# Gathered-row slots moved into the routing phase (three per block instead of two), and the routing store split into four pieces and deferred by one block

A Trainium2 kernel in raw Bass, reviewed for correctness before it was run.

## The reference

~~~python
import math
import jax, jax.numpy as jnp
from jax import lax
import numpy as np
D_MODEL = 1024
BATCH = 1
SEQ = 512
DEPTH = 2
MLA_HEADS = 8
Q_LORA = 384
KV_LORA = 256
QK_NOPE = 64
QK_ROPE = 32
QK_HEAD = QK_NOPE + QK_ROPE
V_HEAD = 64
MLA_WIDTH = MLA_HEADS * V_HEAD
ROPE_BASE = 10000.0
Q_BLOCK = 128
POOL_WINDOWS = (2, 4, 8, 16)
POOL_GROUPS = len(POOL_WINDOWS)
POOL_WIDTH = 512
POOL_GC = POOL_WIDTH // POOL_GROUPS
N_BRANCHES = 2
IN_SPLITS = (Q_LORA, KV_LORA, QK_ROPE, POOL_WIDTH, N_BRANCHES * D_MODEL)
IN_WIDTH = sum(IN_SPLITS)
PEER_HEADS = 8
N_KEYS = 128
N_EXPERTS = N_KEYS * N_KEYS
PEER_KEY_DIM = 256
PEER_HALF = PEER_KEY_DIM // 2
PEER_TOPK = 16
PEER_CHUNK = 128
RMS_EPS = 1e-6
kernel_name = "hybrid_mla_pool_peer_encoder"
def rms_norm(x, g):
    xf = x.astype(jnp.float32)
    y = xf * lax.rsqrt(jnp.mean(xf * xf, axis=-1, keepdims=True) + RMS_EPS)
    return (y * g.astype(jnp.float32)).astype(x.dtype)
def rope_cos_sin(positions):
    inv = ROPE_BASE ** (-jnp.arange(0, QK_ROPE, 2, dtype=jnp.float32) / QK_ROPE)
    ang = positions.astype(jnp.float32)[..., None] * inv
    return jnp.cos(ang), jnp.sin(ang)
def apply_rope(x, cos, sin):
    cos = cos.astype(x.dtype)
    sin = sin.astype(x.dtype)
    x1, x2 = jnp.split(x, 2, axis=-1)
    return jnp.concatenate([x1 * cos - x2 * sin, x1 * sin + x2 * cos], axis=-1)
def block_attention(q, k, v):
    B, S, H, Dh = q.shape
    nb = S // Q_BLOCK
    scale = 1.0 / math.sqrt(Dh)
    qb = q.reshape(B, nb, Q_BLOCK, H, Dh).transpose(1, 0, 2, 3, 4)
    def one(qblk):
        s = jnp.einsum('bqhd,bkhd->bhqk', qblk, k).astype(jnp.float32) * scale
        p = jax.nn.softmax(s, axis=-1).astype(v.dtype)
        return jnp.einsum('bhqk,bkhd->bqhd', p, v)
    o = lax.map(one, qb)
    return o.transpose(1, 0, 2, 3, 4).reshape(B, S, H * V_HEAD)
def mla_branch(c_q, c_kv, k_pe, cos, sin, q_lora_g, kv_lora_g, w_uq, w_ukv, q_head_g, k_head_g, w_o):
    B, S, _ = c_q.shape
    q = (rms_norm(c_q, q_lora_g) @ w_uq).reshape(B, S, MLA_HEADS, QK_HEAD)
    q_nope, q_pe = q[..., :QK_NOPE], q[..., QK_NOPE:]
    q_pe = apply_rope(q_pe, cos[:, :, None, :], sin[:, :, None, :])
    kv = (rms_norm(c_kv, kv_lora_g) @ w_ukv).reshape(B, S, MLA_HEADS, QK_NOPE + V_HEAD)
    k_nope, v = kv[..., :QK_NOPE], kv[..., QK_NOPE:]
    k_pe = apply_rope(k_pe, cos, sin)
    k_pe = jnp.broadcast_to(k_pe[:, :, None, :], (B, S, MLA_HEADS, QK_ROPE))
    q = rms_norm(jnp.concatenate([q_nope, q_pe], axis=-1), q_head_g)
    k = rms_norm(jnp.concatenate([k_nope, k_pe], axis=-1), k_head_g)
    o = block_attention(q, k, v)
    return o @ w_o
def pool_branch(p, pool_w, pool_scale, w_pool_out):
    B, S, _ = p.shape
    pf = p.reshape(B, S, POOL_GROUPS, POOL_GC).astype(jnp.float32)
    cs = jnp.concatenate([jnp.zeros((B, 1, POOL_GROUPS, POOL_GC), jnp.float32),
                          jnp.cumsum(pf, axis=1)], axis=1)
    half = jnp.array(POOL_WINDOWS, dtype=jnp.int32) // 2
    t = jnp.arange(S, dtype=jnp.int32)[:, None]
    lo = jnp.clip(t - half[None, :], 0, S)
    hi = jnp.clip(t + half[None, :], 0, S)
    gidx = jnp.arange(POOL_GROUPS, dtype=jnp.int32)[None, :]
    win_sum = cs[:, hi, gidx] - cs[:, lo, gidx]
    count = (hi - lo).astype(jnp.float32)[None, :, :, None]
    mixed = (win_sum / count - pf).astype(p.dtype)
    y = jnp.einsum('bsgc,gcd->bsgd', mixed, pool_w).reshape(B, S, POOL_WIDTH) * pool_scale
    return y @ w_pool_out
def peer_ffn(xn, wq, sub_keys, expert_u, expert_v):
    B, S, D = xn.shape
    xc = xn.reshape((B * S) // PEER_CHUNK, PEER_CHUNK, D)
    K = PEER_TOPK
    def one(x):
        C = x.shape[0]
        q = (x @ wq).reshape(C, PEER_HEADS, 2, PEER_HALF)
        s = jnp.einsum('chpk,hpnk->chpn', q, sub_keys).astype(jnp.float32)
        top_s, top_i = lax.top_k(s, K)
        cand = top_s[:, :, 0, :, None] + top_s[:, :, 1, None, :]
        best_s, best_j = lax.top_k(cand.reshape(C, PEER_HEADS, K * K), K)
        i1 = jnp.take_along_axis(top_i[:, :, 0], best_j // K, axis=-1)
        i2 = jnp.take_along_axis(top_i[:, :, 1], best_j % K, axis=-1)
        e = i1 * N_KEYS + i2
        g = jax.nn.softmax(best_s, axis=-1).astype(x.dtype)
        u = jnp.take(expert_u, e, axis=0)
        h = jax.nn.gelu(jnp.einsum('cd,chkd->chk', x, u))
        v = jnp.take(expert_v, e, axis=0)
        return jnp.einsum('chk,chkd->cd', g * h, v)
    return lax.map(one, xc).reshape(B, S, D)
def setup_inputs(seed: int = 0) -> dict:
    key = jax.random.key(seed)
    ks = jax.random.split(key, 24)
    f32 = jnp.float32
    def nrm(k, shape, scale):
        return jax.random.normal(k, shape, f32) * scale
    def gain(k, shape):
        return 1.0 + 0.1 * jax.random.normal(k, shape, f32)
    L = DEPTH
    x = jax.random.normal(ks[0], (BATCH, SEQ, D_MODEL), f32)
    offsets = jax.random.randint(ks[1], (BATCH, 1), 0, 4096, dtype=jnp.int32)
    positions = jnp.arange(SEQ, dtype=jnp.int32)[None, :] + offsets
    return {
        "x": x,
        "positions": positions,
        "norm1_g": gain(ks[2], (L, D_MODEL)),
        "w_in": nrm(ks[3], (L, D_MODEL, IN_WIDTH), D_MODEL ** -0.5),
        "q_lora_g": gain(ks[4], (L, Q_LORA)),
        "kv_lora_g": gain(ks[5], (L, KV_LORA)),
        "w_uq": nrm(ks[6], (L, Q_LORA, MLA_HEADS * QK_HEAD), Q_LORA ** -0.5),
        "w_ukv": nrm(ks[7], (L, KV_LORA, MLA_HEADS * (QK_NOPE + V_HEAD)), KV_LORA ** -0.5),
        "q_head_g": gain(ks[8], (L, QK_HEAD)),
        "k_head_g": gain(ks[9], (L, QK_HEAD)),
        "w_o_mla": nrm(ks[10], (L, MLA_WIDTH, D_MODEL), MLA_WIDTH ** -0.5),
        "pool_w": nrm(ks[11], (L, POOL_GROUPS, POOL_GC, POOL_GC), POOL_GC ** -0.5),
        "pool_scale": gain(ks[12], (L, POOL_WIDTH)),
        "w_pool_out": nrm(ks[13], (L, POOL_WIDTH, D_MODEL), POOL_WIDTH ** -0.5),
        "gate_bias": nrm(ks[14], (L, N_BRANCHES, D_MODEL), 0.1),
        "w_out": nrm(ks[15], (L, D_MODEL, D_MODEL), D_MODEL ** -0.5),
        "norm2_g": gain(ks[16], (L, D_MODEL)),
        "peer_wq": nrm(ks[17], (L, D_MODEL, PEER_HEADS * PEER_KEY_DIM), D_MODEL ** -0.5),
        "peer_keys": nrm(ks[18], (L, PEER_HEADS, 2, N_KEYS, PEER_HALF), PEER_HALF ** -0.5),
        "peer_u": nrm(ks[19], (L, N_EXPERTS, D_MODEL), D_MODEL ** -0.5),
        "peer_v": nrm(ks[20], (L, N_EXPERTS, D_MODEL), PEER_HEADS ** -0.5),
    }
def reference(x, positions, norm1_g, w_in, q_lora_g, kv_lora_g, w_uq, w_ukv, q_head_g, k_head_g,
              w_o_mla, pool_w, pool_scale, w_pool_out, gate_bias, w_out, norm2_g,
              peer_wq, peer_keys, peer_u, peer_v):
    B, S, D = x.shape
    cos, sin = rope_cos_sin(positions)
    cuts = list(np.cumsum(IN_SPLITS)[:-1])
    for l in range(DEPTH):
        xn = rms_norm(x, norm1_g[l])
        c_q, c_kv, k_pe, p, g_logits = jnp.split(xn @ w_in[l], cuts, axis=-1)
        a = mla_branch(c_q, c_kv, k_pe, cos, sin, q_lora_g[l], kv_lora_g[l], w_uq[l], w_ukv[l],
                       q_head_g[l], k_head_g[l], w_o_mla[l])
        b = pool_branch(p, pool_w[l], pool_scale[l], w_pool_out[l])
        gates = jax.nn.sigmoid((g_logits.reshape(B, S, N_BRANCHES, D) + gate_bias[l]).astype(jnp.float32)).astype(x.dtype)
        mix = gates[:, :, 0] * a + gates[:, :, 1] * b
        x = x + mix @ w_out[l]
        x = x + peer_ffn(rms_norm(x, norm2_g[l]), peer_wq[l], peer_keys[l], peer_u[l], peer_v[l])
    return x
_drawn_inputs = setup_inputs
def setup_inputs(seed=0):
    import zlib
    import numpy as np
    out = dict(_drawn_inputs(seed))
    spreads = {}
    factors = {}
    for name, (base, spread) in spreads.items():
        noise = np.random.default_rng([zlib.crc32(name.encode()), seed]).standard_normal(out[name].shape)
        drawn = base * np.exp(spread * noise) if base else spread * noise
        out[name] = __import__('jax').numpy.asarray(drawn.astype(out[name].dtype))
    for name, factor in factors.items():
        out[name] = (out[name] * factor).astype(out[name].dtype)
    return out
~~~

## The kernel before

This version passed the check below.

Parts that the change does not touch are left out, as marked.

~~~python
from contextlib import ExitStack
import numpy as np
import concourse.bass as bass
from concourse import mybir
ACT = mybir.ActivationFunctionType
ALU = mybir.AluOpType
AX = mybir.AxisListType.X
F32 = mybir.dt.float32
F32R = mybir.dt.float32r
U32 = mybir.dt.uint32
I32 = mybir.dt.int32
BF16 = mybir.dt.bfloat16
F16T = mybir.dt.float16
GATE_SCALE = 2.0 ** 15
P = 128
LAYERS = 2
SEQ = 512
D = 1024
TT = SEQ // P
KD = D // P
HEADS, NOPE, ROPE, VH = 8, 64, 32, 64
QK = NOPE + ROPE
HALF = ROPE // 2
Q_LORA, KV_LORA = 384, 256
QT_, KVT = Q_LORA // P, KV_LORA // P
GROUPS = 4
PAD = 8
NK = 128
TOPK = 16
CANDS = TOPK + (TOPK - 1) * TOPK // 2
PH = 8
EPS = 1e-6
J_C, J_P, J_KPE, J_UQ, J_UKV, J_POOL, J_WPO = 0, 5, 9, 10, 13, 15, 16
J_GATE, J_WO, J_WOUT, J_WQ, J_U = 20, 36, 40, 48, 64
JOBS = J_U + NK
FILLED = 76
FIRST = 34
FULL = (NK - FILLED) // 4
V_N1, V_N2, V_QG, V_KVG, V_PS, V_GB, V_QH, V_KH, V_ALL = 0, 8, 16, 19, 21, 25, 41, 42, 43
DT = TT - 1
SD = DT * P
TB = 48
NTB = SD // TB
QUAD = 4
RING = 3
EVERY = tuple(range(8))
AT_Q = (EVERY,) + (EVERY[:8],) * (FULL - 1) + ((1, 5), (1, 5), (1, 5))
LOW_AT = (0, 1, 2, 4, 5)
R_FILLS = 40
THREE = 3 * len(AT_Q[1])
STEPS = tuple(range(40 * s // 12, 40 * (s + 1) // 12) for s in range(12))
SLOTS = P
S_ROUTE, S_TURN = 16, 2
NORM_ORDER = ((DT,) + tuple(range(DT)), tuple(range(TT)))
NORM_BANK = (6, 4)
def first_slot(it):
    return S_ROUTE + S_TURN + sum(len(AT_Q[n]) for n in range(it))
EXPERTS = NK * NK
PER = dict(
# ... lines 60 to 62 left out
    taken_by_dve=10, latent_squared=5, latent_summed=1, latent_variance=1, latent_rms=1, kpe_taken=1,
    kpe_transposed=1, window_means=4, pool_product=4, pool_high=4, pool_low=4, qkv_product=8, qkv_taken=8,
    heads_variance=1, heads_rms=1, head_sliced=8, head_transposed=8, head_high=8, head_low=8,
    gate_applied=16, head_scores=32, head_max=32, head_exp=32, probs_transposed=32,
    probs_taken=32, head_output=8, head_stored=8, attn_transposed=4, attn_high=4, attn_low=4, mix_full=8,
    mix_high=8, key_scores=16, key_scores_taken=16, best_shifted=8, best_exp=1, choice_ready=1,
    choice_transposed=3, onehots_ready=48, routed=96, routing_taken=96, routing_stored0=64,
    routing_stored1=64, v_loaded0=1024, v_loaded1=1024, v_high=128, v_low=128, gelu_done=128, weighted=128,
    weighted_high=128, weighted_low=128, routing_loaded0=256, routing_loaded1=256, pair_done=64, output_done=2 * DT,
    residual_added=8 + 2 * TT, projected=8, gain_loaded=16, experts_listed=1, dotted=SLOTS, acted=SLOTS, scored=SLOTS,
    slot_done=SLOTS, rows_gathered0=16 * 43, rows_gathered1=16 * 43, rows_gathered2=16 * 42,
    gelu_stored0=304, gelu_stored1=304, gelu_stored2=304, gelu_stored3=304, gelu_loaded=256,
    late_loaded=48,
)
STARTS = dict(low_part=2, block_used=4, residual_added=7, weighted=4, v_low=2, head_stored=1, key_scores=2,
              key_scores_taken=2, routing_stored0=1, routing_stored1=1, pair_done=2, gelu_done=2, slot_done=3,
              routed=3, routing_taken=2, gate_applied=2)
def program(nc, x, pos, inv_freq, ident, edge, vecs, gains, stream, peer_keys, peer_u, peer_v, peer_rows, out):
    route = nc.dram_tensor("route_dram", [NTB, P, NK, TB], F32, kind="Internal").ap()
    gelus = nc.dram_tensor("gelu_dram", [FILLED, P, SD], F32, kind="Internal").ap()
    ctx = ExitStack()
    with ctx:
        def sb(name, shape, dt=F32):
            return ctx.enter_context(nc.sbuf_tensor(name, shape, dt))
        X = sb("X", [P, TT, D])
        XH = sb("XH", [P, KD, SEQ], F32R)
        XL = sb("XL", [P, KD, SEQ], F32R)
        RAW = sb("RAW", [P, 2, 1024])
        RH = sb("RH", [P, 4, 1024], F32R)
        RL = sb("RL", [P, 4, 1024], F32R)
        IDN = sb("IDN", [P, P])
        IOTA = sb("IOTA", [P, P])
        IOTA4 = sb("IOTA4", [P, TOPK, TT], BF16)
        IOTAB = sb("IOTAB", [P, P], F16T)
        ONES = sb("ONES", [P, 1])
        ROOT = sb("ROOT", [P, 1])
        EDGE = sb("EDGE", [P, GROUPS, 2, PAD])
        VEC = sb("VEC", [P, V_ALL])
        COS = sb("COS", [P, TT, HALF])
        SIN = sb("SIN", [P, TT, HALF])
        NRM = sb("NRM", [P, 3, TT])
        SUMS = sb("SUMS", [P, TT, 2])
        CN = sb("CN", [P, 3, 8])
        HGB = sb("HGB", [P, 2 * KD])
        GQS = sb("GQS", [P, 1])
        LBASE = sb("LBASE", [P, 1])
# ... lines 109 to 117 left out
        K = 1024
        CH = at("CH", 0, [P, 5, SEQ], F32R)
        CL = at("CL", 10 * K, [P, 5, SEQ], F32R)
        SQT = at("SQT", 0, [P, TT * HEADS, QK])
        ROT = at("ROT", 12 * K, [P, 4, TT * HEADS * HALF])
        PR = at("PR", 0, [P, TT, SEQ])
        PT = at("PT", 8 * K, [P, TT, SEQ])
        XS = at("XS", 40 * K, [P, TT, D])
        SQX = at("SQX", 96 * K, [P, TT, D])
        MIXH = at("MIXH", 20 * K, [P, GROUPS, SEQ], F32R)
        MIXL = at("MIXL", 28 * K, [P, GROUPS, SEQ], F32R)
        O = at("O", 20 * K, [P, TT, SEQ])
        QH = at("QH", 28 * K, [P, SEQ], F32R)
        KH = at("KH", 30 * K, [P, SEQ], F32R)
        QL = at("QL", 16 * K, [P, SEQ], F32R)
        KL = at("KL", 18 * K, [P, SEQ], F32R)
        GATE = at("GATE", 36 * K, [P, 2, SEQ])
        QSL = at("QSL", 32 * K, [P, TT, QK])
        KSL = at("KSL", 32 * K + 1536, [P, TT, QK])
        SMALL = at("SMALL", 35 * K, [P, 256])
        RQ = SMALL[:, 0:32].rearrange("p (t h) -> p t h", t=TT)
        RK = SMALL[:, 32:64].rearrange("p (t h) -> p t h", t=TT)
        NMX = SMALL[:, 64:68]
        RSM = SMALL[:, 68:72]
        RIN = SMALL[:, 72:76]
        KPS = SMALL[:, 76:80]
        SQQ = at("SQQ", 84 * K, [P, TT * HEADS, QK])
        ROTQ = at("ROTQ", 84 * K, [P, 4, TT * HEADS * HALF])
        SUMQ = at("SUMQ", 96 * K, [P, TT * HEADS])
        ROTC = at("ROTC", 52 * K, [P, 4, TT, HALF])
        PADDED = at("PADDED", 36 * K, [P, GROUPS, SEQ + 2 * PAD])
        WA = at("WA", 36 * K + 8448, [P, SEQ + 2 * PAD])
        WB = at("WB", 36 * K + 10560, [P, SEQ + 2 * PAD])
        KV = at("KV", 52 * K, [P, TT, D])
        YH = at("YH", 36 * K, [P, GROUPS, SEQ], F32R)
        YL = at("YL", 44 * K, [P, GROUPS, SEQ], F32R)
        OH = at("OH", 52 * K, [P, GROUPS, SEQ], F32R)
        OL = at("OL", 60 * K, [P, GROUPS, SEQ], F32R)
        SQC = at("SQC", 68 * K, [P, 5, SEQ])
        GAB = at("GAB", 68 * K, [P, 2 * KD, SEQ])
        Q = at("Q", 100 * K, [P, TT, HEADS, QK])
        T2 = at("T2", 100 * K, [P, 2, SEQ])
        KPE = at("KPE", 112 * K, [P, TT, ROPE])
        KPT = at("KPT", 114 * K, [P, SEQ])
        KEYS = at("KEYS", 0, [P, 2 * PH * NK])
        QF = at("QF", 8 * K, [P, 2, SEQ])
        SW = at("SW", 12 * K, [P, TT, NK])
        CAND = at("CAND", 14 * K, [P, TT, CANDS])
        CW = at("CW", 18 * K, [P, TT, CANDS])
        EQ = at("EQ", 22 * K, [P, 2, TOPK, TOPK, TT], BF16)
        EQS = at("EQS", 26 * K, [P, 2, TOPK, 8, TT], BF16)
# ... lines 169 to 173 left out
        JHL = at("JHL", 32 * K, [P, 2, TT, TOPK], U32)
        JF = at("JF", 32 * K + 512, [P, 2, TOPK, TT], BF16)
        J8 = at("J8", 42 * K, [P, TOPK, TT], BF16)
        BV = at("BV", 33 * K, [P, TT, P])
        GW = at("GW", 35 * K, [P, TT, P])
        BS = at("BS", 37 * K, [P, TT * PH])
        I12 = at("I12", 38 * K, [P, 2, TT, P])
        I1, I2 = I12[:, 0], I12[:, 1]
        STAGE = [at(f"STAGE{s}", 24 * K * s, [P, NK, TB]) for s in range(2)]
        KEYNO = at("KEYNO", 48 * K, [P, SD // 8, 2, 8, 2], F16T)
        PARTS = at("PARTS", 51 * K, [P, SD // 8, 2, 8, 2], F16T)
        REST = at("REST", 76 * K, [P, 2, SD])
        OAE = at("OAE", 68 * K, [P, 2, 2, 8, P], F16T)
        OB = at("OB", 56 * K, [P, 2, 2, 8, P], F16T)
        VRAW = at("VRAW", 0, [P, 2, D])
        VHI = at("VHI", 8 * K, [P, 4, D], F32R)
        VLO = at("VLO", 24 * K, [P, 4, D], F32R)
        GC = at("GC", 40 * K, [P, 2, NTB, QUAD, TB])
        GEL = at("GEL", 52 * K, [P, QUAD, SD])
        WF = at("WF", 58 * K, [P, 2, SD])
        WHI = at("WHI", 61 * K, [P, 4, SD], F32R)
        WLO = at("WLO", 67 * K, [P, 4, SD], F32R)
        GB = at("GB", 73 * K, [P, QUAD, SD])
        GS = at("GS", 79 * K, [P, 4, SD])
        LIST = at("LIST", 85 * K, [P, SLOTS], U32)
        NUMBER = at("NUMBER", 85 * K + 512, [P, SLOTS])
        GATES = at("GATES", 86 * K, [P, SLOTS])
        DOT = at("DOT", 86 * K + 512, [P, RING])
        ACTED = at("ACTED", 86 * K + 544, [P, RING])
        SHARE = at("SHARE", 86 * K + 576, [P, RING])
        XG = at("XG", 88 * K, [P, D])
        ROWS = at("ROWS", 92 * K, [P, RING, 2 * D])
        GAIN = at("GAIN", 112 * K, [P, D])
        PS = ctx.enter_context(nc.psum_tensor("PS", [P, 8, 512], F32))
        sems = {n: ctx.enter_context(nc.semaphore(n)) for n in PER}
        passed = ctx.enter_context(nc.semaphore("passed"))
        mix_low = ctx.enter_context(nc.semaphore("mix_low"))
        const_in = ctx.enter_context(nc.semaphore("const_in"))
        x_loaded = [ctx.enter_context(nc.semaphore(f"x_loaded{t}")) for t in range(TT)]
        iota_made = ctx.enter_context(nc.semaphore("iota_made"))
        trig_arg = ctx.enter_context(nc.semaphore("trig_arg"))
        trig_made = ctx.enter_context(nc.semaphore("trig_made"))
        stored = ctx.enter_context(nc.semaphore("stored"))
        S = type("Sems", (), sems)
# ... lines 218 to 223 left out
        def _(sp):
# ... lines 225 to 230 left out
            with sp.Fori(0, LAYERS) as l:
                def load_block(src, slot):
                    sp.dma_start(RAW[:, slot, :], src).then_inc(sems[f"block_loaded{slot}"], 16)
                sp.wait_ge(S.residual_added, count(l, "residual_added", 0))
                sp.dma_start(VEC[:], vecs[l]).then_inc(S.vectors_loaded, 16)
                with sp.Fori(0, J_WQ // 4) as i:
                    for k in range(4):
                        sp.wait_ge(S.low_part, count(l, "low_part", 4 * i + k - 1))
                        load_block(stream[l, 4 * i + k], k % 2)
                def load_query(n, q, slot):
                    sp.wait_ge(S.low_part, count(l, "low_part", n - 1))
                    load_block(stream[l, J_WQ + q], slot)
                def load_experts(n, c, slot):
                    sp.wait_ge(S.low_part, count(l, "low_part", n - 1))
                    load_block(peer_u[l, c], slot)
                def store_gelu(f, slot):
                    sp.wait_ge(S.gelu_done, count(l, "gelu_done", f + 1))
                    sp.dma_start(gelus[f], GS[:, slot, :]).then_inc(sems[f"gelu_stored{slot}"], 16)
                load_query(J_WQ, 0, 0)
                load_query(J_WQ + 1, 1, 1)
# ... lines 251 to 258 left out
                def query_and_experts(i, k):
                    n = 44 + 12 * i + 3 * k
                    load_query(n, 4 * i + k, 3 * k % 2)
                    for m in range(2):
                        f = 8 * i + 2 * k + m - 4
                        load_experts(n + 1 + m, f, (3 * k + 1 + m) % 2)
                        store_gelu(f - 4, (2 * k + m) % 4)
                with sp.Fori(1, 3) as i:
                    for k in range(4):
                        query_and_experts(i, k)
                for k in range(2):
                    query_and_experts(3, k)
                for k in range(2):
                    load_query(J_U + 22 + k, 14 + k, k)
                for f in range(24, FIRST):
                    load_experts(J_U + f, f, f % 2)
                    store_gelu(f - 4, f % 4)
                def store_routing(b, s):
                    sp.wait_ge(S.routing_taken, count(l, "routing_taken", 12 * b + 12))
                    sp.dma_start(route[b], STAGE[s][:]).then_inc(sems[f"routing_stored{s}"], 16)
                for k in range(4):
                    load_experts(J_U + FIRST + k, FIRST + k, k % 2)
                    store_gelu(FIRST + k - 4, (FIRST + k) % 4)
                with sp.Fori(0, 2) as i:
                    for r in range(4):
                        for k in range(5):
                            f = FIRST + 4 + 20 * i + 5 * r + k
                            slot = (FIRST + 5 * r + k) % 4
                            load_experts(J_U + f, f, slot % 2)
                            store_gelu(f - 4, slot)
                        store_routing(4 * i + r, r % 2)
                def load_filled(it):
                    sp.wait_ge(S.weighted, count(l, "weighted", 8 * it - 4))
                    sp.dma_start(GC[:, 0].rearrange("p b i t -> p b (i t)"),
                                 route.rearrange("b p (g i) t -> p g b (i t)", i=QUAD)[:, 2 * it]).then_inc(S.routing_loaded0, 16)
                    sp.dma_start(GB[:], gelus.rearrange("(g i) p t -> p g i t", i=QUAD)[:, it]).then_inc(S.gelu_loaded, 16)
                def load_new(it):
                    sp.wait_ge(S.weighted, count(l, "weighted", 8 * it))
                    sp.dma_start(GC[:, 1].rearrange("p b i t -> p b (i t)"),
                                 route.rearrange("b p (g i) t -> p g b (i t)", i=QUAD)[:, 2 * it + 1]).then_inc(
                                     S.routing_loaded1, 16)
                def load_late(it):
                    sp.dma_start(GEL[:], gelus.rearrange("(g i) p t -> p g i t", i=QUAD)[:, 16 + it - FULL]).then_inc(
                        S.late_loaded, 16)
                def load_hidden(it, m):
                    load_experts(J_U + FILLED + 4 * it + m, FILLED + 4 * it + m, m % 2)
                def position(it, q):
                    sp.wait_ge(S.v_low, count(l, "v_low", 8 * it + q - 1))
                    sp.dma_start(VRAW[:, q % 2, :], peer_v[l, 8 * it + q]).then_inc(sems[f"v_loaded{q % 2}"], 16)
                def positions(it, hidden1, hidden2, late=False, last=False, begun=False):
                    for q in range(8):
# ... lines 310 to 319 left out
                        if q == 5:
                            if not last:
                                load_filled(it + 1)
                            if hidden2:
                                load_hidden(it + 2, 0)
                                load_hidden(it + 2, 1)
                def load_next(n):
                    load_experts(J_U + FILLED + n, FILLED + n, n % 2)
                def load_gelus_of_first():
                    for s in range(4):
                        sp.wait_ge(sems[f"gelu_stored{s}"], count(l, f"gelu_stored{s}", 16))
                        apart(sp)
                    sp.dma_start(GB[:], gelus.rearrange("(g i) p t -> p g i t", i=QUAD)[:, 0]).then_inc(S.gelu_loaded, 16)
                def routing_kept():
                    for s in range(2):
                        sp.wait_ge(sems[f"routing_stored{s}"], count(l, f"routing_stored{s}", 64))
                        apart(sp)
                def load_routing_of_first():
                    sp.dma_start(GC[:, 0].rearrange("p b i t -> p b (i t)"),
                                 route.rearrange("b p (g i) t -> p g b (i t)", i=QUAD)[:, 0]).then_inc(S.routing_loaded0, 16)
                load_gelus_of_first()
                load_next(2)
                routing_kept()
                load_routing_of_first()
                position(0, 0)
                position(0, 1)
                load_next(3)
                store_gelu(FILLED - 2, 2)
                load_new(0)
                load_next(4)
                store_gelu(FILLED - 1, 3)
                load_next(5)
                for s in range(4):
                    sp.wait_ge(sems[f"gelu_stored{s}"], count(l, f"gelu_stored{s}", 4 * FILLED))
                    apart(sp)
                positions(0, True, True, begun=True)
                with sp.Fori(1, FULL - 2) as it:
                    positions(it, True, True)
                positions(FULL - 2, True, False)
                positions(FULL - 1, False, False)
                for it in range(FULL, 16):
                    positions(it, False, False, True, it == 15)
            for t in range(TT):
# ... lines 363 to 366 left out
        def _(pe):
            pe.wait_ge(iota_made, 1)
            pe.wait_ge(const_in, 64)
            with pe.Fori(0, LAYERS) as l:
                def passes(acc, sh, sl, mh, ml, first, last):
                    pe.matmul(acc, sh, mh, start=first, stop=False)
                    pe.matmul(acc, sh, ml, start=False, stop=False)
                    return pe.matmul(acc, sl, mh, start=False, stop=last)
                def by_columns(bank, slot, ks=range(KD), norm=None, n=SEQ):
                    for k in ks:
                        if norm is not None:
# ... lines 378 to 382 left out
                def transpose_norm(n, outputs):
                    def rows_of(i, ks):
                        t = NORM_ORDER[n][i]
                        for k in ks:
# ... lines 387 to 562 left out
                pe.wait_ge(S.keys_loaded, count(l, "keys_loaded", 16))
                def fill(f, n, slot, bank, ks=range(KD)):
                    if ks[0] == 0:
                        pe.wait_ge(S.gelu_done, count(l, "gelu_done", f - 1))
                        pe.wait_ge(S.low_part, count(l, "low_part", n + 1))
                    m = by_columns(bank, slot, ks, n=SD)
                    if ks[-1] == KD - 1:
                        m.then_inc(S.block_used, 1)
                def query(n, k, block, slot, fills, norm=None):
                    pe.wait_ge(S.low_part, count(l, "low_part", block + 1))
                    by_columns(2 * (k % 2) if norm is None else 4, slot, norm=norm).then_inc(S.block_used, 1)
                    for a in fills[:1]:
                        fill(*a)
# ... lines 576 to 587 left out
                def query_and_experts(i, k):
                    n = 44 + 12 * i + 3 * k
                    query(4 * i + k, k, n, 3 * k % 4,
                          [(8 * i + 2 * k + m - 4, n + 1 + m, (3 * k + 1 + m) % 4, 6 + m) for m in range(2)])
                with pe.Fori(1, 3) as i:
                    for k in range(4):
                        query_and_experts(i, k)
                for k in range(2):
                    query_and_experts(3, k)
                for k in range(2, 4):
                    query(12 + k, k, J_U + 20 + k, k, [])
                for f in range(24, FIRST - 2):
                    fill(f, J_U + f, f % 4, 6 + f % 2)
                pe.wait_ge(S.choice_ready, count(l, "choice_ready", 1))
                for n, src in enumerate((I1, I2, GW)):
                    for t in range(DT):
                        m = pe.transpose(PS[:, n, t * P:(t + 1) * P], src[:, t, :], IDN[:])
                    m.then_inc(S.choice_transposed, 1)
                for f in (FIRST - 2, FIRST - 1):
                    fill(f, J_U + f, f % 4, 6 + f % 2)
                with pe.Fori(0, 2) as i:
                    for r in range(4):
                        for g in range(12):
                            n = 48 * i + 12 * r + g
                            pe.wait_ge(S.onehots_ready, count(l, "onehots_ready", 24 * i + 6 * r + g // 2 + 1))
                            pe.wait_ge(S.routing_taken, count(l, "routing_taken", n - 1))
                            for t in range(4):
                                for p in range(2):
                                    m = pe.matmul(PS[:, 4 + g % 2, t * P:(t + 1) * P], OAE[:, g // 2 % 2, 0, g % 2 * 4 + t, :],
                                                  OB[:, g // 2 % 2, p, g % 2 * 4 + t, :], start=p == 0, stop=p == 1)
                            m.then_inc(S.routed, 1)
                            for j in range(5):
                                ks = [s % KD for s in STEPS[g] if s // KD == j]
                                if ks:
                                    f = FIRST + 5 * r + j
                                    fill(20 * i + f, J_U + 20 * i + f, f % 4, 6 + f % 2, ks)
                for f in range(FIRST + R_FILLS, FILLED):
                    fill(f, J_U + f, f % 4, 6 + f % 2)
                def hidden(it, m):
                    c = FILLED + 4 * it + m
                    pe.wait_ge(S.gelu_done, count(l, "gelu_done", c - 1))
                    pe.wait_ge(S.low_part, count(l, "low_part", J_U + c + 1))
                    by_columns(6 + m % 2, m, n=SD).then_inc(S.block_used, 1)
                def output(it, pair, first=False, last=False):
                    g = 4 * it + pair
                    pe.wait_ge(S.weighted_low, count(l, "weighted_low", 2 * g + 2))
                    pe.wait_ge(S.v_low, count(l, "v_low", 2 * g + 2))
                    for o in range(2 * DT):
                        t, h = divmod(o, 2)
                        for i in range(2):
                            s, tok, w = 2 * (pair % 2) + i, slice(t * P, (t + 1) * P), slice(h * 512, (h + 1) * 512)
                            m = passes(PS[:, o, :], WHI[:, s, tok], WLO[:, s, tok], VHI[:, s, w], VLO[:, s, w],
                                       first and i == 0, last and i == 1)
# ... lines 641 to 656 left out
                for m in range(4):
                    hidden(0, m)
                pe.wait_ge(S.routing_taken, count(l, "routing_taken", 96))
                apart(pe)
                outputs_and_hidden(0, True)
# ... lines 662 to 670 left out
        def _(act):
# ... lines 672 to 696 left out
            with act.Fori(0, LAYERS) as l:
                def hi(i, j):
                    n = 4 * i + j
                    act.wait_ge(sems[f"block_loaded{j % 2}"], 16 * (l * (JOBS // 2) + 2 * i + j // 2 + 1))
                    act.wait_ge(S.block_used, count(l, "block_used", n - 3))
                    act.activation(RH[:, j % 4, :], RAW[:, j % 2, :], ACT.Copy).then_inc(S.high_part, 1)
# ... lines 703 to 809 left out
                def take_query(n, k, block, bank):
                    act.wait_ge(S.block_used, count(l, "block_used", block + 1))
                    act.wait_ge(S.key_scores, count(l, "key_scores", n - 1))
                    act.activation(QF[:, k % 2, :], PS[:, bank, :], ACT.Copy).then_inc(S.taken_by_act, 1)
                def fill_gelu(f, n, turn, slot):
                    act.wait_ge(S.block_used, count(l, "block_used", n + 1))
                    if not isinstance(f, int) or f >= 4:
                        act.wait_ge(sems[f"gelu_stored{slot}"], count(l, f"gelu_stored{slot}", 16 * turn))
                    act.activation(GS[:, slot, :], PS[:, 6 + slot % 2, 0:SD], ACT.Gelu_apprx_tanh).then_inc(S.gelu_done, 1)
                for q in range(4):
                    n = J_WQ + q if q < 2 else 44 + 3 * q
# ... lines 821 to 854 left out
                                   scale=GATES[:, bass.ds(k, 1)]).then_inc(S.scored, 1)
                score(0, 0)
                for i in range(2):
                    for r in range(4):
                        s = r % 2
                        hi(5 * i, J_U + FIRST + 5 * r + 2)
                        act.wait_ge(sems[f"routing_stored{s}"], count(l, f"routing_stored{s}", 16 * (2 * i + r // 2)))
                        for g in range(12):
                            act.wait_ge(S.routed, count(l, "routed", 48 * i + 12 * r + g + 1))
                            act.activation(STAGE[s][:, :, 4 * g:4 * g + 4], PS[:, 4 + g % 2, :].rearrange("p (t i) -> p i t", t=4),
                                           ACT.Copy, scale=1 / GATE_SCALE).then_inc(S.routing_taken, 1)
                            if g % 8 == 3:
                                k = 8 * i + 2 * r + g // 8 + 1
                                score(k, k % RING)
                            for j in range(5):
                                if KD * j + KD - 1 in STEPS[g]:
                                    f = FIRST + 5 * r + j
                                    fill_gelu(20 * i + f, J_U + 20 * i + f, 5 * i + f // 4, f % 4)
                                    if j < 4:
                                        hi(5 * i, J_U + f + 3)
                for f in range(FIRST + R_FILLS, FILLED):
                    hi(0, J_U + f + 2)
                    fill_gelu(f, J_U + f, f // 4, f % 4)
                    k = S_ROUTE + 1 + f - FIRST - R_FILLS
                    if k <= S_ROUTE + S_TURN:
                        score(k, k % RING)
                def hidden_gelu(it, m):
                    act.wait_ge(S.block_used, count(l, "block_used", J_U + FILLED + 4 * it + m + 1))
                    act.activation(GEL[:, m, :], PS[:, 6 + m % 2, 0:SD], ACT.Gelu_apprx_tanh).then_inc(S.gelu_done, 1)
                def position(it, q):
                    n = 8 * it + q
                    act.wait_ge(sems[f"v_loaded{q % 2}"], 16 * (l * 64 + 4 * it + q // 2 + 1))
                    act.wait_ge(S.pair_done, count(l, "pair_done", 4 * it + q // 2 - 1))
                    act.activation(VHI[:, q % 4, :], VRAW[:, q % 2, :], ACT.Copy).then_inc(S.v_high, 1)
                    act.wait_ge(S.weighted, count(l, "weighted", n + 1))
                    act.activation(WHI[:, q % 4, :], WF[:, q % 2, :], ACT.Copy).then_inc(S.weighted_high, 1)
                def positions(n, it, j, now, next1, next2):
# ... lines 892 to 942 left out
        def _(dve):
# ... lines 944 to 948 left out
            POSF, ANG, TURN = WA[:, 0:TT], ROTC[:, 2], ROTC[:, 3]
# ... lines 950 to 992 left out
            with dve.Fori(0, LAYERS) as l:
# ... lines 994 to 1235 left out
                for n in range(3):
                    dve.wait_ge(S.choice_transposed, count(l, "choice_transposed", n + 1))
                    if n < 2:
                        dve.tensor_copy(KEYNO[:, :, n], by_unit(PS[:, n, 0:SD]).unsqueeze(3).to_broadcast([P, SD // 8, 8, 2]))
# ... lines 1240 to 1249 left out
                def dot(c, use):
                    dve.wait_ge(sems[f"rows_gathered{c}"], count(l, f"rows_gathered{c}", 16 * (use + 1)))
                    dve.scalar_tensor_tensor(ROWS[:, c, 0:D], ROWS[:, c, 0:D], 1.0, XG[:], ALU.mult, ALU.mult,
                                             accum_out=DOT[:, c:c + 1]).then_inc(S.dotted, 1)
# ... lines 1254 to 1261 left out
                dot(0, 0)
                dve.wait_ge(S.low_part, count(l, "low_part", J_U + FIRST + 1))
                apart(dve)
                for r in range(8):
                    for u in range(6):
# ... lines 1267 to 1271 left out
                        numbers = IOTAB[:].rearrange("p (i d) -> p i d", d=2).unsqueeze(1).to_broadcast([P, 16, P // 2, 2])
                        dve.wait_ge(S.routed, count(l, "routed", 2 * n - 2))
                        dve.tensor_tensor(tokens(OAE[:, slot]), numbers, of_tokens(KEYNO, 2), ALU.is_equal)
                        dve.drain()
                        m = dve.tensor_tensor(OB[:, slot].rearrange("p r t (i d) -> p r (t i) d", d=2),
                                              OAE[:, slot, 1].rearrange("p t (i d) -> p (t i) d", d=2).unsqueeze(1).to_broadcast(
                                                  [P, 2, 8 * P // 2, 2]), of_tokens(PARTS, 2), ALU.mult)
                        m.then_inc(S.onehots_ready, 1)
                        dve.drain()
                        if u in LOW_AT:
                            low(0, J_U + FIRST + 5 * r + LOW_AT.index(u) + 1)
                        if u % 4 == 1:
                            k = 2 * r + u // 4
                            add_row(k, k % RING)
                            dot((k + 1) % RING, (k + 1) // RING)
                for k in range(S_ROUTE, S_ROUTE + S_TURN):
                    low(0, J_U + FIRST + R_FILLS + 1 + k - S_ROUTE)
                    add_row(k, k % RING)
                    dot((k + 1) % RING, (k + 1) // RING)
                    dve.drain()
                for n in range(J_U + FIRST + R_FILLS + 1 + S_TURN, J_U + FILLED + 2):
                    low(0, n)
                dve.drain()
                def position(it, q):
                    n = 8 * it + q
                    if q >= QUAD and isinstance(it, int) and it >= FULL:
                        gelu = GEL[:, q - QUAD, :]
                        dve.wait_ge(S.late_loaded, count(l, "late_loaded", 16 * (it - FULL + 1)))
                    elif q >= QUAD:
                        gelu = GEL[:, q - QUAD, :]
                        dve.wait_ge(S.gelu_done, count(l, "gelu_done", FILLED + 4 * it + q - QUAD + 1))
                    else:
                        gelu = GB[:, q, :]
                        dve.wait_ge(S.gelu_loaded, count(l, "gelu_loaded", 16 * it + 16))
                    kind = q // QUAD
                    dve.wait_ge(sems[f"routing_loaded{kind}"], count(l, f"routing_loaded{kind}", 16 * it + 16))
                    dve.tensor_tensor(WF[:, q % 2, :].rearrange("p (b t) -> p b t", b=NTB),
                                      gelu.rearrange("p (b t) -> p b t", b=NTB),
                                      GC[:, kind, :, q % QUAD, :], ALU.mult).then_inc(S.weighted, 1)
                    dve.wait_ge(S.v_high, count(l, "v_high", n + 1))
                    dve.tensor_tensor(VLO[:, q % 4, :], VRAW[:, q % 2, :], VHI[:, q % 4, :].bitcast(F32),
                                      ALU.subtract).then_inc(S.v_low, 1)
                    dve.wait_ge(S.weighted_high, count(l, "weighted_high", n + 1))
                    dve.tensor_tensor(WLO[:, q % 4, :], WF[:, q % 2, :], WHI[:, q % 4, :].bitcast(F32),
# ... lines 1316 to 1347 left out
        def _(pool):
# ... lines 1349 to 1352 left out
            with pool.Fori(0, LAYERS) as l:
# ... lines 1354 to 1378 left out
                with pool.Fori(J_WO // 4 + 1, (J_U + FIRST - 2) // 4) as i:
                    for k in range(4):
                        low(i, k)
                def gather(k):
                    pool.wait_ge(S.slot_done, count(l, "slot_done", k - 2))
                    apart(pool)
                    pool.indirect_dma_start(ROWS[:, k % RING, :], None, peer_rows,
                                            bass.IndirectOffsetOnAxis(ap=LIST[:, k:k + 1], axis=0)).then_inc(
                                                sems[f"rows_gathered{k % RING}"], 16)
                def low_of(n):
                    low(0, n)
                for n in range(4 * ((J_U + FIRST - 2) // 4), J_U + FIRST):
                    low_of(n)
                low_of(J_U + FIRST)
                pool.wait_ge(S.experts_listed, count(l, "experts_listed", 1))
                for k in range(RING):
                    gather(k)
                for i in range(8):
                    for k in range(2):
                        gather(2 * i + k + RING)
                for k in range(S_TURN):
                    gather(S_ROUTE + k + RING)
                pool.wait_ge(S.low_part, count(l, "low_part", J_U + FILLED + 2))
                apart(pool)
                for n in range(J_U + FILLED + 2, J_U + FILLED + 6):
                    low_of(n)
                for it in range(16):
                    for q in range(8):
                        if q in AT_Q[it]:
                            k = first_slot(it) + AT_Q[it].index(q) + RING
                            if k < SLOTS:
                                gather(k)
                        if q == 3 and it + 1 < FULL:
                            low_of(J_U + FILLED + 4 * it + 6)
                            low_of(J_U + FILLED + 4 * it + 7)
# ... lines 1414 to 1416 left out
def laid_out(x, positions, norm1_g, w_in, q_lora_g, kv_lora_g, w_uq, w_ukv, q_head_g, k_head_g,
# ... lines 1418 to 1420 left out
    L = LAYERS
# ... lines 1422 to 1455 left out
    return {
        "x": x,
        "pos": np.ascontiguousarray(positions.reshape(TT, P).T),
        "inv_freq": np.tile(inv, (P, 1)),
        "ident": np.eye(P, dtype=f),
        "edge": np.tile(edge.reshape(1, -1), (P, 1)),
# ... lines 1462 to 1469 left out
def kernel(**inputs):
# ... lines 1471 to 1474 left out
    aps = {n: nc.dram_tensor(f"in_{n}", a.shape, mybir.dt.from_np(a.dtype), kind="ExternalInput").ap()
           for n, a in arrays.items()}
    out = nc.dram_tensor("out", (1, SEQ, D), F32, kind="ExternalOutput").ap()
# ... lines 1478 to 1481 left out
~~~

## The change

The change moves gathered-expert work for the last token tile out of the output phase and into the routing phase. Each of the eight routing blocks now handles three row slots instead of two, full output trips after the first handle seven instead of eight, and the last three trips take 4, 3 and 3. Each routing block's store to `route` is cut into four 32-key pieces, issued between the expert loads of the next block so that one large transfer does not sit in front of them. SP and PE unroll their two-trip loops so that block numbers become Python integers, and one expert load moves ahead of the wait for the routing stores.

~~~diff
--- before.py
+++ after.py
@@ -43,15 +43,15 @@
 NTB = SD // TB
 QUAD = 4
 RING = 3
 EVERY = tuple(range(8))
-AT_Q = (EVERY,) + (EVERY[:8],) * (FULL - 1) + ((1, 5), (1, 5), (1, 5))
+AT_Q = (EVERY,) + (EVERY[:7],) * (FULL - 1) + ((0, 2, 4, 6), (1, 3, 5), (1, 3, 5))
 LOW_AT = (0, 1, 2, 4, 5)
 R_FILLS = 40
 THREE = 3 * len(AT_Q[1])
 STEPS = tuple(range(40 * s // 12, 40 * (s + 1) // 12) for s in range(12))
 SLOTS = P
-S_ROUTE, S_TURN = 16, 2
+S_ROUTE, S_TURN = 24, 2
 NORM_ORDER = ((DT,) + tuple(range(DT)), tuple(range(TT)))
 NORM_BANK = (6, 4)
 def first_slot(it):
     return S_ROUTE + S_TURN + sum(len(AT_Q[n]) for n in range(it))
@@ -65,10 +65,10 @@
     heads_variance=1, heads_rms=1, head_sliced=8, head_transposed=8, head_high=8, head_low=8,
     gate_applied=16, head_scores=32, head_max=32, head_exp=32, probs_transposed=32,
     probs_taken=32, head_output=8, head_stored=8, attn_transposed=4, attn_high=4, attn_low=4, mix_full=8,
     mix_high=8, key_scores=16, key_scores_taken=16, best_shifted=8, best_exp=1, choice_ready=1,
-    choice_transposed=3, onehots_ready=48, routed=96, routing_taken=96, routing_stored0=64,
-    routing_stored1=64, v_loaded0=1024, v_loaded1=1024, v_high=128, v_low=128, gelu_done=128, weighted=128,
+    choice_transposed=3, onehots_ready=48, routed=96, routing_taken=96, routing_stored0=256,
+    routing_stored1=256, v_loaded0=1024, v_loaded1=1024, v_high=128, v_low=128, gelu_done=128, weighted=128,
     weighted_high=128, weighted_low=128, routing_loaded0=256, routing_loaded1=256, pair_done=64, output_done=2 * DT,
     residual_added=8 + 2 * TT, projected=8, gain_loaded=16, experts_listed=1, dotted=SLOTS, acted=SLOTS, scored=SLOTS,
     slot_done=SLOTS, rows_gathered0=16 * 43, rows_gathered1=16 * 43, rows_gathered2=16 * 42,
     gelu_stored0=304, gelu_stored1=304, gelu_stored2=304, gelu_stored3=304, gelu_loaded=256,
@@ -272,22 +272,25 @@
                     load_query(J_U + 22 + k, 14 + k, k)
                 for f in range(24, FIRST):
                     load_experts(J_U + f, f, f % 2)
                     store_gelu(f - 4, f % 4)
-                def store_routing(b, s):
-                    sp.wait_ge(S.routing_taken, count(l, "routing_taken", 12 * b + 12))
-                    sp.dma_start(route[b], STAGE[s][:]).then_inc(sems[f"routing_stored{s}"], 16)
+                def store_routing(b, piece):
+                    keys = slice(NK // 4 * piece, NK // 4 * (piece + 1))
+                    if piece == 0:
+                        sp.wait_ge(S.routing_taken, count(l, "routing_taken", 12 * b + 12))
+                    sp.dma_start(route[b, :, keys], STAGE[b % 2][:, keys, :]).then_inc(sems[f"routing_stored{b % 2}"], 16)
                 for k in range(4):
                     load_experts(J_U + FIRST + k, FIRST + k, k % 2)
                     store_gelu(FIRST + k - 4, (FIRST + k) % 4)
-                with sp.Fori(0, 2) as i:
-                    for r in range(4):
-                        for k in range(5):
-                            f = FIRST + 4 + 20 * i + 5 * r + k
-                            slot = (FIRST + 5 * r + k) % 4
-                            load_experts(J_U + f, f, slot % 2)
-                            store_gelu(f - 4, slot)
-                        store_routing(4 * i + r, r % 2)
+                for half in range(2):
+                    with sp.Fori(0, 1):
+                        for b in range(4 * half, 4 * half + 4):
+                            for k in range(5):
+                                f = FIRST + 4 + 5 * b + k
+                                load_experts(J_U + f, f, f % 2)
+                                if b > 0 and k < 4:
+                                    store_routing(b - 1, k)
+                                store_gelu(f - 4, f % 4)
                 def load_filled(it):
                     sp.wait_ge(S.weighted, count(l, "weighted", 8 * it - 4))
                     sp.dma_start(GC[:, 0].rearrange("p b i t -> p b (i t)"),
                                  route.rearrange("b p (g i) t -> p g b (i t)", i=QUAD)[:, 2 * it]).then_inc(S.routing_loaded0, 16)
@@ -331,20 +334,23 @@
                         apart(sp)
                     sp.dma_start(GB[:], gelus.rearrange("(g i) p t -> p g i t", i=QUAD)[:, 0]).then_inc(S.gelu_loaded, 16)
                 def routing_kept():
                     for s in range(2):
-                        sp.wait_ge(sems[f"routing_stored{s}"], count(l, f"routing_stored{s}", 64))
+                        sp.wait_ge(sems[f"routing_stored{s}"], count(l, f"routing_stored{s}", 256))
                         apart(sp)
                 def load_routing_of_first():
                     sp.dma_start(GC[:, 0].rearrange("p b i t -> p b (i t)"),
                                  route.rearrange("b p (g i) t -> p g b (i t)", i=QUAD)[:, 0]).then_inc(S.routing_loaded0, 16)
+                store_routing(7, 0)
+                load_next(2)
+                for piece in range(1, 4):
+                    store_routing(7, piece)
                 load_gelus_of_first()
-                load_next(2)
+                load_next(3)
                 routing_kept()
                 load_routing_of_first()
                 position(0, 0)
                 position(0, 1)
-                load_next(3)
                 store_gelu(FILLED - 2, 2)
                 load_new(0)
                 load_next(4)
                 store_gelu(FILLED - 1, 3)
@@ -604,24 +610,25 @@
                         m = pe.transpose(PS[:, n, t * P:(t + 1) * P], src[:, t, :], IDN[:])
                     m.then_inc(S.choice_transposed, 1)
                 for f in (FIRST - 2, FIRST - 1):
                     fill(f, J_U + f, f % 4, 6 + f % 2)
-                with pe.Fori(0, 2) as i:
-                    for r in range(4):
-                        for g in range(12):
-                            n = 48 * i + 12 * r + g
-                            pe.wait_ge(S.onehots_ready, count(l, "onehots_ready", 24 * i + 6 * r + g // 2 + 1))
-                            pe.wait_ge(S.routing_taken, count(l, "routing_taken", n - 1))
-                            for t in range(4):
-                                for p in range(2):
-                                    m = pe.matmul(PS[:, 4 + g % 2, t * P:(t + 1) * P], OAE[:, g // 2 % 2, 0, g % 2 * 4 + t, :],
-                                                  OB[:, g // 2 % 2, p, g % 2 * 4 + t, :], start=p == 0, stop=p == 1)
-                            m.then_inc(S.routed, 1)
-                            for j in range(5):
-                                ks = [s % KD for s in STEPS[g] if s // KD == j]
-                                if ks:
-                                    f = FIRST + 5 * r + j
-                                    fill(20 * i + f, J_U + 20 * i + f, f % 4, 6 + f % 2, ks)
+                for i in range(2):
+                    with pe.Fori(0, 1):
+                        for r in range(4):
+                            for g in range(12):
+                                n = 48 * i + 12 * r + g
+                                pe.wait_ge(S.onehots_ready, count(l, "onehots_ready", 24 * i + 6 * r + g // 2 + 1))
+                                pe.wait_ge(S.routing_taken, count(l, "routing_taken", n - 1))
+                                for t in range(4):
+                                    for p in range(2):
+                                        m = pe.matmul(PS[:, 4 + g % 2, t * P:(t + 1) * P], OAE[:, g // 2 % 2, 0, g % 2 * 4 + t, :],
+                                                      OB[:, g // 2 % 2, p, g % 2 * 4 + t, :], start=p == 0, stop=p == 1)
+                                m.then_inc(S.routed, 1)
+                                for j in range(5):
+                                    ks = [s % KD for s in STEPS[g] if s // KD == j]
+                                    if ks:
+                                        f = FIRST + 5 * r + j
+                                        fill(20 * i + f, J_U + 20 * i + f, f % 4, 6 + f % 2, ks)
                 for f in range(FIRST + R_FILLS, FILLED):
                     fill(f, J_U + f, f % 4, 6 + f % 2)
                 def hidden(it, m):
                     c = FILLED + 4 * it + m
@@ -857,15 +864,15 @@
                 for i in range(2):
                     for r in range(4):
                         s = r % 2
                         hi(5 * i, J_U + FIRST + 5 * r + 2)
-                        act.wait_ge(sems[f"routing_stored{s}"], count(l, f"routing_stored{s}", 16 * (2 * i + r // 2)))
+                        act.wait_ge(sems[f"routing_stored{s}"], count(l, f"routing_stored{s}", 64 * (2 * i + r // 2)))
                         for g in range(12):
                             act.wait_ge(S.routed, count(l, "routed", 48 * i + 12 * r + g + 1))
                             act.activation(STAGE[s][:, :, 4 * g:4 * g + 4], PS[:, 4 + g % 2, :].rearrange("p (t i) -> p i t", t=4),
                                            ACT.Copy, scale=1 / GATE_SCALE).then_inc(S.routing_taken, 1)
-                            if g % 8 == 3:
-                                k = 8 * i + 2 * r + g // 8 + 1
+                            if g % 4 == 3:
+                                k = 12 * i + 3 * r + g // 4 + 1
                                 score(k, k % RING)
                             for j in range(5):
                                 if KD * j + KD - 1 in STEPS[g]:
                                     f = FIRST + 5 * r + j
@@ -1279,10 +1286,10 @@
                         m.then_inc(S.onehots_ready, 1)
                         dve.drain()
                         if u in LOW_AT:
                             low(0, J_U + FIRST + 5 * r + LOW_AT.index(u) + 1)
-                        if u % 4 == 1:
-                            k = 2 * r + u // 4
+                        if u % 2 == 1:
+                            k = 3 * r + u // 2
                             add_row(k, k % RING)
                             dot((k + 1) % RING, (k + 1) // RING)
                 for k in range(S_ROUTE, S_ROUTE + S_TURN):
                     low(0, J_U + FIRST + R_FILLS + 1 + k - S_ROUTE)
@@ -1393,10 +1400,10 @@
                 pool.wait_ge(S.experts_listed, count(l, "experts_listed", 1))
                 for k in range(RING):
                     gather(k)
                 for i in range(8):
-                    for k in range(2):
-                        gather(2 * i + k + RING)
+                    for k in range(3):
+                        gather(3 * i + k + RING)
                 for k in range(S_TURN):
                     gather(S_ROUTE + k + RING)
                 pool.wait_ge(S.low_part, count(l, "low_part", J_U + FILLED + 2))
                 apart(pool)
~~~

## The check

The check is the build for the chip, then a run in the instruction-level simulator with its race detector on. The run must end, and the outputs must be finite and agree with the reference within bounds. The ways it can end:

A. it passes
B. a data race: two accesses to the same memory (SBUF, PSUM or DRAM) that nothing orders, a PSUM bank conflict among them
C. a semaphore race: a wait that different increments can meet, or an increment or clear that is not ordered with a wait and can change what the wait sees
D. deadlock or hang: instructions wait on each other for ever, whether the build finds the cycle, the simulator stops, or the run times out
E. NaN or inf turns up in an output or on the way
F. wrong values: finite, but they differ from the reference by more than the check allows
G. a read of memory that was never written or still holds another tile's data, or an access out of bounds
H. the build refuses the kernel: no space, an operand or instruction that the hardware rules do not allow, or a check of the builder such as low-precision accumulation
I. the chip stops the program with an error

## The review, before the run

**Slot arithmetic (highest risk).**
- `AT_Q` gives 8 + 12·7 + 4 + 3 + 3 = 102 slots. With `S_ROUTE + S_TURN` = 26 that makes 128 = `SLOTS`.
- DVE: `k = 3 * r + u // 2` at u = 1, 3, 5 gives rows 0..23 and dots 1..24 after `dot(0, 0)`. The turn adds rows 24 and 25 and dots 25 and 26.
- ACT: `12 * i + 3 * r + g // 4 + 1` gives scores 1..24, then 25 and 26.
- Pool: gathers 0..2, 3..26, 27 and 28. The first gather in the output phase is `first_slot(0) + RING` = 29, with no gap or repeat.
- At it=14 the gathers are 125..127; it=15 is stopped by `k < SLOTS`.
- `THREE` = 21 is still a multiple of `RING`, so ring numbers stay periodic in symbolic loops. The omitted `positions` bodies can only be judged through these constants.

**Deadlock inside a routing block.**
- The new pair is ACT's score at g=7 and DVE's dot after u=3.
- That dot needs `routed` 12r+4, score 3r+1 (ACT g=3) and the low part at u=2, which needs the high part ACT makes after the gelu at g=2. All come before ACT g=7.
- The low part at u=5 needs the high part ACT makes at g=7 after its score, and that score needs only u=3. No cycle.
- PE's fills start at g = 0, 2, 5, 7, 9, and none of the low parts they need waits for that fill or a later one.

**SP order.**
- In block b, SP stores piece k of b−1 after loading expert FIRST+4+5b+k.
- Piece 3 needs the low part of FIRST+5b+5 (DVE r=b, u=5) and, through the preceding `store_gelu`, the gelu of FIRST+5b+2 (ACT r=b, g=7).
- ACT's `routing_stored` wait in block b+1 needs exactly those pieces of b−1, so it depends only on block b's work.
- `hi(5 * i, J_U + FIRST + 5 * r + 2)` comes before that wait, so SP's next load is not held behind it.
- ACT's high parts at g = 2, 4, 7, 9 need loads that depend on DVE u = 0, 1, 2, 4 and, through SP's order, on earlier ACT work. Closed.

**STAGE reuse and `routing_stored`.**
- Four pieces of +16 per block and four blocks per parity give 256, matching `PER`.
- ACT waits for 64·(2i + r//2), all pieces of every earlier block in that buffer.
- The Trainium skill's page "DMA: Bandwidth & Descriptors" says only the full increment shows that data landed, and that DMAs sharing a semaphore can fill each other's counts. Here every wait asks for the whole total. Block b+2's pieces are issued only after ACT finished b+2, which is after its wait on b. No foreign increment can meet the wait.
- Pieces 1–3 carry no wait, but SP has already passed piece 0's `routing_taken` wait.
- `routing_kept` waits for 256 on both semaphores before GC or VRAW overwrite STAGE.

**Tail.**
- GB (73–79K) overlaps OAE (68–76K). `load_gelus_of_first` still follows `store_routing(7, 0)`, which waits for `routing_taken` 96, so PE has finished with OAE.
- The earlier `load_next(3)` waits for low part 77 before reusing RAW slot 1. DVE makes it after the turn rows, from ACT's `hi` 77 and scores 24 and 25.
- The gelu stores ACT needs there (70 and 71) are already in SP's loop. Nothing in that chain waits for a later SP instruction.

**ROWS ring.** `gather(k)` waits for `slot_done` k−2, so the previous user of the ring slot is done. Per-ring totals stay 43, 43 and 42.

**Indices and shapes.** `route[b, :, keys]` and the STAGE slice are both [128, 32, 48]. The slots `f % 2` and `f % 4` equal the old ones because 20i is a multiple of 4. PE indices are unchanged.

**Numerics.** Rows are still added in the order k = 0..127, so sums do not change.

**Least trusted.** The one-trip `with sp.Fori(0, 1):` and `with pe.Fori(0, 1):` are unusual and rely on the builder accepting one trip and scoping its values properly. The omitted slot code in ACT and DVE comes next.

Chances: A 87, B 3, C 2, D 3, E 0.5, F 1.5, G 0.5, H 2, I 0.5.

Forecast: A.

## The result

The version passed the check. It also gave the right result on a Trainium2 chip.

## Which parts matter

Each of these was run through the same check:

- the change without its part at lines 69 to 278 (from `choice_transposed=3, onehots_ready=48, routed=96, routing_taken=96, ro`) of the kernel before: was refused by the build ("IndexError: list index out of range /   line 1483, in kernel: program(nc, out=out, **aps) /   line 223, in program: @block.sync")
- the change without its part at lines 282 to 335 (from `with sp.Fori(0, 2) as i:`) of the kernel before: deadlocked ("DeadlockException: Deadlock detected! / simulate(): machine quiescent with 34 timeline(s) still parked — deadlock: /   core 0 I-10552: parked on SemWait { wait: SyncWait { sync_type: semaphore, id: 157, ant_name: Some("routing_stored0"), wait_mode: sem_ge_reg, wait_value: None, wait_reg: Some("Activation_tmp_10549") }, receive_overhead_ns: 4 }")
- the change without its part at lines 608 to 861 (from `with pe.Fori(0, 2) as i:`) of the kernel before: failed with a data race ("RaceCondition: Single-core race (core 0) / WRITE(STAGE0_105) without proper synchronization with prior op READ(STAGE0_105) that updates routing_stored0 to 65, but this WRITE only waited on routing_stored0 >= 49. The prior op is SDMA packets on HWDGE queue of SP (qSPDynamicHW) engines 0,1,2,3,4,5,6,7,8,9,10,11,12,13,14,15 (#167 on engine 0). / Prior Instruction I-967 :  SP DMACopy out=[dt.float32@route_dram_set+4608:[[6144, 128], [1, 1536]]] in=[dt.float32@STAGE0_105_set+4608:[[6144, 128], [1, 1536]]] queue=qSPDynamicHW mode=Copy oob_is_err=True cce_op=Al")

## Why

The change holds because the counts on `routing_stored0` and `routing_stored1` were moved together with the stores. Three runs with a part left out bear on this.

**The stage wait.** ACT rewrites `STAGE[s]` every second block. Each block now sends four DMAs of +16, so a finished block adds 64, and ACT waits for `64 * (2 * i + r // 2)`: 0, 64, 128, 192 for the four blocks of one parity.

The run that left out lines 608 to 861 put this wait back to 16 per block, and the PE loop back to its old form, and failed with a data race. The READ it names starts at element 4608 of STAGE0 and of `route_dram`. 4608 is 96·48, so this is piece 3 of block 0, the fourth +16. The reverted wait never asks for more than 48 in a layer (i=1, r=2), so it cannot cover that piece. The message gives 65 and 49, one above 64 and 48; `STARTS` lists `routing_stored0=1`, which fits, though the lines that use it are left out. The message does not name the write's block.

**The stores.** SP must be able to issue all four pieces of block b−1 without any ACT work that comes after ACT's wait in block b+1. `if b > 0 and k < 4: store_routing(b - 1, k)` does that.

The run that left out lines 282 to 335 kept the call `store_routing(4 * i + r, r % 2)`, which sends one piece per block. In code order:
- ACT in the first layer passes blocks 0 and 1, then at i=0, r=2 waits for 64 on `routing_stored0`, ahead of its loop over g.
- SP sends one piece of block 0 (+16 on that semaphore) and one of block 1 (the other semaphore). Its next piece for `routing_stored0`, of block 2, stands behind `routing_taken` 36.
- ACT has made 24 and makes more only after its wait.

So ACT waits for SP, and SP waits for ACT. The reported park is on `routing_stored0`, in an Activation register wait, which agrees.

**The store function.** With lines 69 to 278 left out, the old `store_routing(b, s)` gets piece numbers as `s`. `STAGE` has two entries, so `STAGE[2]` raises the reported IndexError. The `PER` totals went back in the same run, so their own effect is not shown.

**The tail.** `store_routing(7, 0)` comes before `load_gelus_of_first`, so GB is filled only after `routing_taken` 96, when PE has finished with OAE. `routing_kept` waits for 256 on both semaphores before GC and VRAW reuse the stage bytes. A 64 left there would stand for one block instead of four; that slip alone was not run.

**Slots.** 24 + 2 + 8 + 12·7 + 4 + 3 + 3 = 128. DVE uses `3 * r + u // 2`, ACT `12 * i + 3 * r + g // 4 + 1`, Pool `3 * i + k + RING`; all walk the same slots. Ring reuse rests on `slot_done` k−2. `THREE` = 21 stays a multiple of `RING`. An engine left at two per block would fall out of step; not run.

**New waits inside a block.** ACT's score at g=7 needs DVE's dot after u=3, which needs `routed` 12r+4 and parts made from ACT's g=2. Both are earlier in ACT's order.

**Not settled.** No run isolates the slot shift, the PE loop or the earlier `load_next(3)`. No run isolates the slot code in the omitted lines either. Nothing shows whether the kernel got faster.

## On a chip

The version also gave the right result on a Trainium2 chip, so a first chip run is not open; how many runs or inputs that covers is not shown. The Trainium skill's page "DMA: Bandwidth & Descriptors" warns that DMAs in flight on one semaphore can fill each other's counts; here the four pieces share one, and every wait asks for the full total of all pieces issued, so by the code it does not rest on timing.

## The review in hindsight

The forecast was right. The step that decided it was the count of `routing_stored`: "ACT waits for 64·(2i + r//2), all pieces of every earlier block in that buffer", together with "No foreign increment can meet the wait". The run with the old 16-per-block wait raced at this place.

The SP-order paragraph, that the wait in block b+1 "needs exactly those pieces of b−1", was the other load-bearing step. The run with the old SP loop deadlocked on that wait.

The place it trusted least, the one-trip `Fori` loops, turned out to build and run. The review found the STAGE wait closed rather than doubtful, and it was; but the left-out runs show that a partial edit at this wait or at the store loop breaks the kernel; none of them tests the loop form alone.

## What to carry to other kernels

When one DMA is cut into several on the same semaphore, keep each DMA's own increment, count the increments again, and change every wait and the per-layer total to match: a wait left at the old step raced, and a store loop left at the old number of pieces deadlocked. Check that each wait asks for the sum of all pieces that can have been issued on that semaphore by the time it passes, except those issued only after the counted ones had landed, since among pieces in flight together a smaller count does not tell which piece landed. When stores are deferred, check in code order that the last piece is issued on work that comes before the wait for it.
